# A change to a kernel

A Trainium2 kernel in raw Bass. Each change is traced through the code before it is run; then its result is given, and at the end why.

## The inputs

From the reference program:

~~~python
D_MODEL = 1024
BATCH = 1
SEQ = 256
DEPTH = 1
CHUNK = 64
D_CONV = 512
CONV_WIDTH = 31
N_HEADS = 8
HEAD_DIM = 64
D_ATTN = N_HEADS * HEAD_DIM
D_MIX = D_CONV + D_ATTN
Q_BLOCK = 128
D_FF = 2816
EPS = 1e-6
N_IN = 2 * D_CONV + 3 * D_ATTN + N_HEADS
DEPTH_2 = 2
PLE_DIM = 256
N_A_LAYERS = DEPTH_2 // 2
N_B_LAYERS = DEPTH_2 - N_A_LAYERS
GDN_HEADS = 8
GDN_HEAD_DIM = 128
GDN_WIDTH = GDN_HEADS * GDN_HEAD_DIM
CONV_WIDTH_2 = 4
GDN_CHUNK = 64
SB_HEADS = 8
SB_HEAD_DIM = 128
SB_WIDTH = SB_HEADS * SB_HEAD_DIM
SB_BLOCK = 128
FFN_HIDDEN = -(-8 * D_MODEL // (3 * 256)) * 256
_drawn_inputs = setup_inputs
def setup_inputs(seed=0):
    out = dict(first_inputs(seed))
    for name, value in second_inputs(seed + 1).items():
        if name != "x":
            out[name + "_2"] = value
    return out
def setup_inputs(seed=0):
    import zlib
    import numpy as np
    out = dict(_drawn_inputs(seed))
    spreads = {}
    factors = {'conv_ln_b': 4.036,
     'ffn2_norm': 3.006,
     'ln_mix_2': 3.091,
     'ln_ffn_2': 3.456,
     'ln_ple_2': 8.0,
     'gdn_norm_2': 5.851,
     'kv_norm_2': 5.529,
     'k_norm_2': 8.0,
     'sb_q_norm_2': 8.0}
    for name, (base, spread) in spreads.items():
        noise = np.random.default_rng([zlib.crc32(name.encode()), seed]).standard_normal(out[name].shape)
        drawn = base * np.exp(spread * noise) if base else spread * noise
        out[name] = __import__('jax').numpy.asarray(drawn.astype(out[name].dtype))
    for name, factor in factors.items():
        out[name] = (out[name] * factor).astype(out[name].dtype)
    return out
~~~

## The kernel

This version passes the check below. Parts that the changes do not touch are left out, as marked.

~~~python
from contextlib import ExitStack
import math
import concourse.bass as bass
from concourse import mybir
F32 = mybir.dt.float32
F32R = mybir.dt.float32r
ALU = mybir.AluOpType
ACT = mybir.ActivationFunctionType
AX_X = mybir.AxisListType.X
P = 128
EPS = 1e-6
BIG = 1e30
def build_program(nc, a, out):
    SEQ, D = a["x"].shape[1:]
    NT = SEQ // P
# ... lines 16 to 20 left out
    TAPS = a["conv_w"].shape[1]
# ... lines 22 to 25 left out
    HG = H2 // 4
# ... lines 27 to 32 left out
    PE_TAPS = 6
# ... lines 34 to 88 left out
    with ExitStack() as ctx:
# ... lines 90 to 92 left out
        def sem(name):
            if name not in made:
                made[name] = ctx.enter_context(nc.semaphore(name))
            return made[name]
# ... lines 97 to 107 left out
        bank = [ctx.enter_context(nc.psum_tensor(f"bank{i}", [P, 512], F32)) for i in range(8)]
# ... lines 109 to 113 left out
        with ExitStack() as lent:
            core_hi, core_lo = (lent.enter_context(nc.sbuf_tensor(n, [P, KD * SEQ], F32)) for n in ("core_hi", "core_lo"))
        xThi = sb("xThi", [P, KD, SEQ], F32R)
        xTlo = sb("xTlo", [P, KD, SEQ], F32R)
# ... lines 118 to 130 left out
        attn_gain = sb("attn_gain", [P, DC])
        forget_b = sb("forget_b", [P, H1])
        narrow = sb("narrow", [P, KD, 24])
        narrow_m = sb("narrow_m", [P, KD, 2, H1], F32R)
        narrow_g = sb("narrow_g", [P, KD, 2, 2 * H2], F32R)
        fold_m = sb("fold_m", [2 * H1, H1])
        fold_g = sb("fold_g", [4 * H2, 2 * H2])
        a_log = sb("a_log", [P, H2])
        dt_bias = sb("dt_bias", [P, H2])
        head_gain = sb("head_gain", [P, 3, P])
        GDNG, KG, QG = range(3)
        def region(always, *turns):
            got = []
            with ExitStack() as phase:
                got += [phase.enter_context(nc.sbuf_tensor(n, s, d)) for n, s, d in always]
                for specs in turns:
                    with ExitStack() as turn:
                        got += [turn.enter_context(nc.sbuf_tensor(n, s, d)) for n, s, d in specs]
            return got
        hThi, hTlo, hnat, silu, p_in, pThi, pTlo, pp, gate_s, row_chan, row_tap, row_tap4 = region(
            [("hThi", [P, KF, SEQ], F32R), ("hTlo", [P, KF, SEQ], F32R),
             ("hnat", [P, 2, NT, 256], F32), ("silu", [P, 2, NT, 256], F32)],
            [("p_in", [P, NT, PLE], F32), ("pThi", [P, 2, SEQ], F32R), ("pTlo", [P, 2, SEQ], F32R),
             ("pp", [P, NT, D], F32), ("gate_s", [P, NT, D], F32)],
            [("row_chan", [CT, P], F32), ("row_tap", [TAPS, DC], F32), ("row_tap4", [W4, QKV * P], F32)])
        (u, gs, y, a_nat, ln_row, qz, kz, v1, mask1, mask_r, ident_r, diag, zf, zfe, lf, cumx, p2, pT1, nmx, rsum, rinv, yA,
         yst, yms, yrs, y_nat, flT, c_sums, c_nmean, c_ssq, c_var, c_rstd) = region([
            ("u", [P, CT, PAD + SEQ], F32), ("gs", [P, CT, SEQ], F32), ("y", [P, CT, SEQ], F32),
            ("a_nat", [P, NT, DC], F32), ("ln_row", [P, 3, DC], F32),
            ("qz", [P, H1, SEQ], F32), ("kz", [P, H1, SEQ], F32), ("v1", [P, NT, DC], F32),
            ("mask1", [P, P], F32), ("mask_r", [P, P], F32R), ("ident_r", [P, P], F32R), ("diag", [P, CT * PE_TAPS, P], F32),
            ("zf", [P, NT, H1], F32), ("zfe", [P, NT, H1], F32),
            ("lf", [P, NT, H1], F32), ("cumx", [P, NT, H1 // 2, D1 + 1], F32),
            ("p2", [P, 2, 384], F32), ("pT1", [P, 2, 384], F32), ("nmx", [P, H1, NT], F32),
            ("rsum", [P, NT, H1], F32), ("rinv", [P, NT, H1], F32), ("yA", [P, NT, DC], F32),
            ("yst", [P, NT], F32), ("yms", [P, NT], F32), ("yrs", [P, NT], F32),
            ("y_nat", [P, NT, DC], F32), ("flT", [2 * H1, SEQ], F32), ("c_sums", [P, NT], F32), ("c_nmean", [P, NT], F32),
            ("c_ssq", [P, 2, NT], F32), ("c_var", [P, 2, NT], F32), ("c_rstd", [P, 2, NT], F32)])
# ... lines 169 to 175 stand in the diff
             ("dg", [P, 4, P], F32), ("dec", [P, 4, P], F32), ("AT", [P, HG, 4, P], F32),
# ... lines 177 to 183 stand in the diff
            ("vs", [P, NT, D], F32), ("kn", [P, NT, D], F32), ("xThi2", [P, KD, SEQ], F32R), ("xTlo2", [P, KD, SEQ], F32R),
            ("skT", [P, H2, SEQ], F32), ("sqT", [P, H2, SEQ], F32), ("sab", [P, H2, 384], F32), ("sq_s", [P, D], F32),
            ("smask", [P, 384], F32), ("sbig", [P, P], F32),
            ("neg_tri", [P, P], F32), ("neg_one", [P, P], F32), ("kss", [P, 2, NT, H2], F32), ("kms", [P, 2, NT, H2], F32),
            ("krs", [P, 2, NT, H2], F32)])
        def units(flat, n):
            return [flat[:, i * 512:(i + 1) * 512].rearrange("p (h c) -> p h c", h=4) for i in range(n)]
        flat = {name: x.rearrange("p a b -> p (a b)") for name, x in
                (("xs", xs[:]), ("u4", u4[:]), ("y4", y4[:]))}
        v0, c0, c1, x0, qk1 = (units(v_or_TU, HG), units(core_hi, 2 * HG), units(core_lo, HG), units(flat["xs"], 2 * HG),
                               units(flat["y4"], HG))
        A_, QK = [AT[:, g] for g in range(HG)] + x0[:HG], [QKT[:, g] for g in range(HG)] + qk1
        U, T = x0[HG:] + c0[:HG], [dg[:]] + c0[HG:] + c1[:1]
        Y = [flat["u4"][:, i * 256:(i + 1) * 256] for i in range(2 * HG)]
        UNITS = NT * HG
        vn = sq4[:, 0:2, :].rearrange("p a t -> p (a t)").rearrange("p (h c) -> p h c", h=4)
        vne = sq4[:, 2:4, :].rearrange("p a t -> p (a t)").rearrange("p (h c) -> p h c", h=4)
        DEC = (dec, vne)
        VN, VNE, R2, TQ = (vn, v0[0]), (vne, v0[1]), (dg, dec), units(flat["u4"], HG)
        o2 = xs
        G_, GL, ROWA, ROWQ, COL, CKS, CQS, CVN, BETA, TMP = range(10)
        raw_in = [sem(f"raw_in{i}") for i in range(RAW)]
        w_hi, w_half, w_lo, w_used = sem("w_hi"), sem("w_half"), sem("w_lo"), sem("w_used")
        def out_bank(t, h):
            return bank[(6, 7, 2, 3)[2 * t + h]]
        arrived, total = [], [0] * RAW
        for w, pieces in enumerate(slots):
            if w >= 2:
                total[w % RAW] += 16 * len(pieces)
            arrived.append(total[w % RAW])
        def ahead(follows):
            return {"up1": 3, "up2": 3, "up3": 3, "ple_g0": 4, "kv": 4, "ple_g1": 4}.get(follows, 2)
        FIRST, PIECES = 2, 4
        def split_done(w, piece=PIECES - 1):
            return PIECES * w + piece + 1 if w < FIRST else w + 1 + FIRST * (PIECES - 1)
        HALVED = sorted(first[x] + i for x in ("mix", "up1", "gdn", "up2", "ple_g0", "kv", "up3", "ple_g1")
                        for i in range(1, ahead(x)))
# ... lines 221 to 239 left out
        def _(sp):
# ... lines 241 to 289 left out
            for t in range(NT):
                for b in range(2):
                    c = slice(b * 512, (b + 1) * 512)
# ... lines 293 to 305 left out
        def _(act):
# ... lines 307 to 312 left out
            def split(n):
                while split_to[0] < min(n, NSLOT):
# ... lines 315 to 318 left out
                    act.activation(whi[w % SPLIT][:], raw[w % RAW][:], ACT.Copy).then_inc(w_hi, 1)
                    split_to[0] += 1
            def norm_sum(n, t, ready, value):
# ... lines 322 to 336 left out
                for b in range(2):
                    c = slice(b * 512, (b + 1) * 512)
                    if b:
                        act.wait_ge(ready, value)
                    ins = act.activation(junk[:, c], X[:, t, c], ACT.Square, scale=1.0 / ROOT_D, accum_out=sumsq[:, 2 * n + t, b:b + 1])
                ins.then_inc(sem("norm_ss"), 1)
            def turn_hi(name, t, dst=None, halves=range(2)):
                dst = dst or xThi
                for b in halves:
                    act.wait_ge(sem("turn_T"), 4 * turn(name) + 2 * t + b + 1)
                    act.activation(dst[:, 4 * b:4 * b + 4, t * P:(t + 1) * P],
                                   bank[4 + b][:].rearrange("p (k c) -> p k c", k=4),
                                   ACT.Copy).then_inc(sem("turn_hi"), 1)
# ... lines 350 to 364 left out
            def ffn(f):
                def hidden_hi(j):
                    act.wait_ge(sem("ffn_T"), NBLK * f + j + 1)
                    act.activation(hThi[:, 2 * j:2 * j + 2, :], bank[4 + j % 2][:].rearrange("p (k c) -> p k c", k=2),
                                   ACT.Copy).then_inc(sem("ffn_hi"), 1)
                for j in range(NBLK):
                    s = up_slot(f, j)
                    beside = f >= 2 and j == BESIDE
                    if f >= 2 and j == BESIDE - 2:
                        act.wait_ge(sem("p_T"), f - 1)
                        act.activation(pThi[:].rearrange("p k t -> p (k t)"), bank[6][:], ACT.Copy).then_inc(sem("p_hi"), 1)
                    if beside:
                        e = first[f"ple_p{f - 2}"]
                        split(e + SPLIT)
                        for t in range(NT):
                            act.wait_ge(*((sem("pp_mm0"), f - 1) if t == 0 else (w_used, e + 1)))
                            for h in range(2):
                                ins = act.activation(pp[:, t, h * 512:(h + 1) * 512], bank[6 + h][:], ACT.Copy)
# ... lines 383 to 399 left out
                    if f == 0 and j == 4:
                        act.wait_ge(sem("consts_in"), 16 * N_LOADS)
                        act.activation(narrow_m[:, :, 0, :], narrow[:, :, 0:H1], ACT.Copy)
                        act.activation(narrow_g[:, :, 0, :], narrow[:, :, H1:], ACT.Copy).then_inc(did("narrow_hi"), 1)
                split(first[f"down{f}"] + SPLIT)
                hidden_hi(NBLK - 1)
            def mixer1():
# ... lines 407 to 409 left out
                for t in range(NT):
                    ins = act.activation(a_nat[:, t, :], bank[t][:], ACT.Copy)
                ins.then_inc(did("m_a"), 1)
                act.wait_ge(*once("m_flx"))
                act.activation(flT[:], bank[6][0:2 * H1, 0:SEQ], ACT.Copy).then_inc(did("m_flT"), 1)
                def diagonals(taps):
                    for k in taps:
                        for c in range(CT):
                            ins = act.activation(diag[:, CT * k + c, :], ident[:], ACT.Copy,
                                                 scale=tap[:, c, TAPS - PE_TAPS + k:TAPS - PE_TAPS + k + 1])
# ... lines 420 to 434 left out
                for i in range(2):
                    for r in range(2):
                        rows = slice(r * D1, (r + 1) * D1)
                        ins = act.activation(qz[rows, 4 * i + r:4 * i + r + 3:2, :],
                                             bank[4 + i][rows, :].rearrange("p (c t) -> p c t", c=2), ACT.Copy, scale=D1 ** -0.5)
# ... lines 440 to 442 left out
                act.activation(cumx[:, :, :, 0], z6[:, :, :, 1], ACT.Copy)
                act.activation(cumx[:, :, :, D1], z6[:, :, :, 0], ACT.Copy).then_inc(did("m_cum_in"), 1)
                split(s + 7 + SPLIT)
                act.activation(ident_r[:], ident[:], ACT.Copy)
                act.activation(mask_r[:], mask1[:], ACT.Copy)
                diagonals(range(PE_TAPS // 2, PE_TAPS)).then_inc(did("m_diag1"), 1)
                split(s + 8 + SPLIT)
                for i in range(2):
                    for r in range(2):
                        rows = slice(r * D1, (r + 1) * D1)
                        ins = act.activation(kz[rows, 4 * i + r:4 * i + r + 3:2, :],
                                             bank[i][rows, :].rearrange("p (c t) -> p c t", c=2), ACT.Copy)
                ins.then_inc(did("m_k"), 1)
                act.wait_ge(*once("m_cumT"))
                for i in range(2):
                    for r in range(2):
                        row = slice((1 - r) * D1, (1 - r) * D1 + 1)
                        ins = act.activation(kz[row, 4 * i + r:4 * i + r + 3:2, :],
                                             bank[4 + i][row, :].rearrange("p (c t) -> p c t", c=2), ACT.Copy)
# ... lines 462 to 465 left out
                for t in range(NT):
                    ins = act.activation(v1[:, t, :], bank[2 + t][:], ACT.Copy)
                ins.then_inc(did("m_v"), 1)
                for h in range(H1 + 2):
                    if h == 3:
                        split(s + 10 + SPLIT)
                    if h < H1:
# ... lines 473 to 475 left out
                        for t in range(NT):
                            c = slice(0, P) if t == 0 else slice(P, 384)
# ... lines 478 to 480 left out
                    if h >= 2:
# ... lines 482 to 485 left out
                        act.activation(pT1[:, g % 2, :], bank[4 + g % 2][:, 0:384], ACT.Copy).then_inc(sem("at_pT"), 1)
                act.preload_act_table(ACT.Silu)
                def attention_hi(t):
                    act.wait_ge(sem("a_T"), t + 1)
                    act.activation(xThi[:, CT:KD, t * P:(t + 1) * P], bank[4 + t][:].rearrange("p (k c) -> p k c", k=4),
                                   ACT.Copy).then_inc(sem("a_hi"), 1)
# ... lines 492 to 494 left out
                for t in range(NT):
                    act.wait_ge(sem("c_T"), t + 1)
                    act.activation(y_nat[:, t, :], bank[t][:], ACT.Copy, accum_out=c_sums[:, t:t + 1]).then_inc(sem("c_sum"), 1)
# ... lines 498 to 512 left out
                for t in range(NT):
                    act.wait_ge(sem("c_outT"), t + 1)
                    act.activation(xThi[:, 0:CT, t * P:(t + 1) * P], bank[t][:].rearrange("p (k c) -> p k c", k=4),
                                   ACT.Copy).then_inc(sem("c_hi"), 1)
                split(last_group("mix_out") + SPLIT)
            def mixer2():
# ... lines 519 to 525 left out
                act.activation(abT, bank[7][0:4 * H2, 0:SEQ], ACT.Copy).then_inc(did("g_abT"), 1)
# ... lines 527 to 542 left out
                for b in range(6):
                    split(s + 2 * b + 1 + SPLIT)
                    if b == 5:
                        act.wait_ge(sem("g_ss"), 4)
                        step(act.activation(lkq[:].rearrange("p t h -> p (t h)"), bank[6][:, 0:4 * H2], ACT.Ln, bias=eps_col[:, 0:1]))
                        act.activation(lkq[:], lkq[:], ACT.Copy, scale=-0.5).then_inc(did("g_lkq"), 1)
# ... lines 549 to 551 left out
                        for g in range(HG):
                            act.wait_ge(sem("g_kn"), g + 1)
                            act.activation(knat[:, 4 * g:4 * g + 4, :].rearrange("p h c -> p (h c)"), bank[4 + g][:], ACT.Copy)\
# ... lines 555 to 558 left out
                    for i in range(2):
                        ins = act.activation(u4[:, 2 * i:2 * i + 2, PAD4:], bank[2 * (b % 2) + i][:].rearrange("p (c t) -> p c t", c=2),
                                             ACT.Copy)
                    ins.then_inc(sem("g_u"), 1)
                    if b == 1:
                        act.wait_ge(*once("g_cum"))
                        act.activation(vec[:, G_:GL + 1, :, :].rearrange("p v t h -> p (v t h)"), bank[7][:, 320:320 + 4 * H2], ACT.Copy)\
                        .then_inc(did("g_cum_in"), 1)
                        act.wait_ge(*once("g_masks"))
                        act.activation(gident_r[:], ident[:], ACT.Copy)
                        act.activation(gmask_r[:], maskT[:], ACT.Copy).then_inc(did("g_mask_r"), 1)
                    if b == 5:
                        decay(0)
                    split(s + 2 * b + 2 + SPLIT)
                    if b == 5:
                        for n in range(1, UNITS):
                            decay(n)
                    act.wait_ge(sem("g_conv"), 4 * W4 * (b + 1))
                    dst = qkT[:, 4 * b:4 * b + 4, :] if b < 4 else vT[:, 4 * (b - 4):4 * (b - 4) + 4, :]
                    ins = act.activation(dst, y4[:], ACT.Silu)
                    if b < 4:
                        step(ins)
                        if b:
                            act.wait_ge(sem("g_ss"), b)
                        act.activation(sq4[:], dst, ACT.Square).then_inc(sem("g_sq"), 1)
                    else:
                        ins.then_inc(sem("g_v"), 1)
                act.wait_ge(w_used, s + 14)
                for t in range(NT):
                    ins = act.activation(sg[:, t, 512:], bank[t][:], ACT.Copy)
                ins.then_inc(sem("g_gate"), 1)
                for n in range(UNITS, 2 * UNITS):
                    decay(n)
                split(s + 14 + SPLIT)
                act.wait_ge(sem("g_gate"), 2)
                act.activation(sg[:, :, 512:], sg[:, :, 512:], ACT.Silu).then_inc(sem("g_silu"), 1)
                act.wait_ge(*once("g_vexp"))
                for q in range(UNITS):
                    t, g = q // HG, q % HG
                    act.wait_ge(sem("g_vn"), q + 1)
                    for h in range(4):
                        ins = act.activation(bv[:, t, (4 * g + h) * P:(4 * g + h + 1) * P], bank[4 + q][:, h * P:(h + 1) * P], ACT.Copy,
                                             scale=vec[:, BETA, t, 4 * g + h:4 * g + h + 1])
# ... lines 602 to 608 stand in the diff
                    if g == HG - 1:
                        ins.then_inc(sem("g_oss"), 1)
                for g in range(HG):
                    act.wait_ge(sem("r_vn"), g + 1)
                    act.activation(VN[g][:].rearrange("p h c -> p (h c)"), bank[g][:], ACT.Copy).then_inc(sem("r_vn_in"), 1)
                for g in range(HG):
                    act.wait_ge(sem("r_S"), g + 1)
                    act.activation(S[:, 4 * g:4 * g + 4, :].rearrange("p h c -> p (h c)"), bank[4 + g][:], ACT.Copy)\
                        .then_inc(sem("r_S_in"), 1)
                for g in range(HG):
                    act.wait_ge(sem("r_o"), g + 1)
                    head_squares(0, g, lambda h: bank[2 + g][:, (h % 4) * P:(h % 4 + 1) * P])
                for g in range(HG):
                    act.wait_ge(sem("r_vn"), HG + g + 1)
                    act.activation(VN[g][:].rearrange("p h c -> p (h c)"), bank[6 + g][:], ACT.Copy).then_inc(sem("r_vn_in"), 1)
                turn_hi("gdn", 0)
                for g in range(HG):
                    act.wait_ge(sem("r_o1"), g + 1)
                    head_squares(1, g, lambda h: o2[:, 1, h * P:(h + 1) * P])
                turn_hi("gdn", 1)
                split(last_group("gdn_out") + SPLIT)
            def embed(i, m_before, n):
                norm(n, m_before, f"ple_g{i}")
                m = WIDE.index(f"ple_g{i}")
                split(last_group(f"ple_g{i}") + SPLIT)
                def gate(t):
                    for h in range(2):
                        wait_wide(act, m, t, h)
                        act.activation(gate_s[:, t, h * 512:(h + 1) * 512], out_bank(t, h)[:], ACT.Sigmoid).then_inc(sem("gate_s"), 1)
                return gate
            def mixer3(gate):
                s = first["kv"]
                def evacuate(b, dst):
                    for t in range(NT):
                        ins = act.activation(dst[:, t, (b % 2) * 512:(b % 2 + 1) * 512], bank[2 * (b % 2 if b < 4 else 0) + t][:],
                                             ACT.Copy)
                    ins.then_inc(sem("s_kqv"), 1)
# ... lines 646 to 652 left out
                def turned_heads(i, b, dst):
                    for t in range(NT):
                        act.wait_ge(sem("s_kT"), 4 * i + 2 * b + t + 1)
                        act.activation(dst[:, 4 * b:4 * b + 4, t * P:(t + 1) * P],
                                       bank[4 + t][:].rearrange("p (k c) -> p k c", k=4), ACT.Copy).then_inc(sem("s_kT_in"), 1)
                def exp_abs(heads):
# ... lines 659 to 661 left out
                    for h in heads:
                        act.wait_ge(sem("sb_abs"), h + 1)
                        act.activation(sab[:, h, :], sab[:, h, :], ACT.Exp, scale=-1.0).then_inc(sem("sb_exp"), 1)
# ... lines 665 to 711 left out
                for pair in range(H2 // 2):
# ... lines 713 to 715 left out
                    act.activation(xs[:, :, pair * 256:(pair + 1) * 256].rearrange("p t (h c) -> p h t c", h=2),
                                   z_bank(2 * pair)[:].rearrange("p (h t c) -> p h t c", h=2, t=2), ACT.Copy)\
# ... lines 718 to 721 left out
            def piece_hi(w, k):
                c = slice(k * 512, (k + 1) * 512)
                act.wait_ge(piece_in(w, k), 16)
                act.activation(whi[w][:, c], raw[w][:, c], ACT.Copy).then_inc(w_hi, 1)
            def first_hi(t, b):
                act.wait_ge(sem("turn_T"), 2 * t + b + 1)
                act.activation(xThi[:, 4 * b:4 * b + 4, t * P:(t + 1) * P], bank[4 + b][:].rearrange("p (k c) -> p k c", k=4),
                               ACT.Copy).then_inc(sem("turn_hi"), 1)
# ... lines 730 to 764 left out
        def _(pool):
# ... lines 766 to 770 left out
            def select(ap, cmp, fill, base, pattern, by_partition):
                return pool.affine_select(out=ap, in_=ap, compare_op=cmp, fill=fill, base=base, pattern=pattern,
                                          channel_multiplier=by_partition)
# ... lines 774 to 778 left out
            select(ident[:], ALU.not_equal, 1.0, 0, [[-1, P]], 1)
            select(upto[:], ALU.is_ge, 0.0, 0, [[1, P]], -1).then_inc(did("consts"), 1)
            pool.memset(fold_m[:], 0.0)
            step(pool.memset(fold_g[:], 0.0))
            for i in range(2):
                select(fold_m[:], ALU.not_equal, 1.0, -i * H1, [[-1, H1]], 1)
                ins = select(fold_g[:], ALU.not_equal, 1.0, -2 * i * H2, [[-1, 2 * H2]], 1)
# ... lines 786 to 790 left out
                step(pool.tensor_scalar(mean, sums, 1.0 / width, EPS, ALU.mult, ALU.add))
                pool.tensor_tensor(dst, mean, half[:, 0:sums.shape[-1]], ALU.pow).then_inc(sem(names[1]), 1)
            def norm(n, tiles=range(NT)):
                for t in tiles:
                    c = slice(2 * n + t, 2 * n + t + 1)
                    if n == 0:
                        root(rstd[:, c], meansq[:, c], sumsq[:, c, 0], D, ("norm_ss", "norm_rstd"), nth(n, t))
                        continue
                    pool.wait_ge(sem("norm_ss"), nth(n, t))
                    step(pool.tensor_scalar(meansq[:, c], sumsq[:, 2 * n + t, 0:1], sumsq[:, 2 * n + t, 1:2], EPS, ALU.add, ALU.add))
                    pool.tensor_tensor(rstd[:, c], meansq[:, c], half[:, 0:1], ALU.pow).then_inc(sem("norm_rstd"), 1)
            def mixer1():
                norm(1)
                pool.wait_ge(w_used, first["mix"])
                pool.memset(u[:, :, 0:PAD], 0.0).then_inc(did("m_zero_u"), 1)
                step(pool.memset(mask1[:], 0.0))
                select(mask1[:], ALU.is_ge, -BIG, 0, [[-1, P]], 1)
                pool.memset(kz[:], 0.0)
                pool.memset(cumx[:], 0.0)
                step(pool.memset(qz[:], 0.0))
                pool.memset(qz[0:1, 1:H1:2, :], -1.0)
                pool.memset(qz[D1:D1 + 1, 0:H1:2, :], -1.0).then_inc(did("m_minus"), 1)
                for t in range(NT):
                    root(yrs[:, t:t + 1], yms[:, t:t + 1], yst[:, t:t + 1], DC, ("a_ss", "a_rs"), t + 1)
                for i, name in enumerate(("c_ss", "c_rms")):
                    for t in range(NT):
                        root(c_rstd[:, i, t:t + 1], c_var[:, i, t:t + 1], c_ssq[:, i, t:t + 1], DC, (name, "c_rs"), t + 1)
            def mixer2():
                for t in range(NT):
                    norm(FINAL, (t,))
                    pool.wait_ge(sem("norm_rstd"), nth(FINAL, t))
                    c = slice(2 * FINAL + t, 2 * FINAL + t + 1)
                    step(pool.tensor_scalar(final_sq[:, t:t + 1], rstd[:, c], rstd[:, c], 1.0 / D, ALU.mult, ALU.mult))
                    c = slice(2 * FINAL + 2 + t, 2 * FINAL + 2 + t + 1)
                    pool.wait_ge(sem("norm_ss"), nth(FINAL + 1, t))
                    step(pool.tensor_scalar(meansq[:, c], sumsq[:, c, 0], final_sq[:, t:t + 1], EPS, ALU.mult, ALU.add))
                    pool.tensor_tensor(rstd[:, c], meansq[:, c], half[:, 0:1], ALU.pow).then_inc(sem("norm_rstd"), 1)
# ... lines 828 to 833 stand in the diff
                step(pool.memset(v, -1.0))
                step(select(v, ALU.is_ge, 0.0, 0, [[-2, 64], [0, 1]], 1))
                select(v, ALU.is_ge, 0.0, 0, [[2, 64], [0, 1]], -1)
                select(maskT[:], ALU.is_ge, -BIG, 0, [[1, P]], -1)
                views = [lvl[:, l - 1, :].rearrange("p (i j) -> p i j", j=2 ** l) for l in range(1, 6)]
                for i, v in enumerate(views):
                    b = 2 ** (i + 1)
                    ins = select(v, ALU.is_ge, 0.0, -b, [[-2 * b, 64 // b], [0, b]], 1)
                step(ins)
                for i, v in enumerate(views):
                    b = 2 ** (i + 1)
                    ins = select(v, ALU.is_ge, 0.0, 2 * b - 1, [[2 * b, 64 // b], [0, b]], -1)
                ins.then_inc(did("g_masks"), 1)
                pool.wait_ge(*once("g_zero"))
                for t in range(NT):
                    root(ors[:, t, :], oms[:, t, :], oss[:, t, :], P, ("g_oss", "g_ors"), t + 1)
            def mixer3():
                norm(7)
                pool.wait_ge(w_used, first["kv"])
                pool.memset(smask[:], 1.0)
                pool.memset(sbig[:], 0.0)
                pool.memset(neg_one[:], -1.0)
                step(pool.memset(neg_tri[:], -1.0))
                for c in (0, 2 * P):
                    select(smask[:, c:c + P], ALU.is_ge, 0.0, -1, [[1, P]], -1)
                select(sbig[:], ALU.is_ge, -BIG, -1, [[1, P]], -1)
                select(neg_tri[:], ALU.is_ge, 0.0, 0, [[-1, P]], 1).then_inc(did("s_masks"), 1)
                for i in range(2):
                    for b in range(2):
                        for t in range(NT):
                            h = slice(4 * b, 4 * b + 4)
                            root(krs[:, i, t, h], kms[:, i, t, h], kss[:, i, t, h], P, ("s_kss", "s_krs"), 4 * i + 2 * b + t + 1)
            norm(0)
            mixer1()
            norm(2)
            mixer2()
            norm(5)
            norm(6)
            mixer3()
            norm(9)
            norm(10)
        @block.vector
        def _(dve):
            split_to = [FIRST]
# ... lines 878 to 882 left out
            def split(n):
                while split_to[0] < min(n, NSLOT):
                    w = split_to[0]
                    dve.wait_ge(w_hi, split_done(w))
                    if w in HALVED:
                        c = slice(0, SLOT // 2)
                        dve.tensor_tensor(wlo[w % SPLIT][:, c], raw[w % RAW][:, c], whi[w % SPLIT][:, c].bitcast(F32),
                                          ALU.subtract).then_inc(w_half, 1)
                    c = slice(SLOT // 2 if w in HALVED else 0, SLOT)
# ... lines 892 to 894 left out
            def norm_scale(n, t):
# ... lines 896 to 903 left out
                for b in range(2):
                    part = slice(b * 512, (b + 1) * 512)
                    dve.scalar_tensor_tensor(out=xs[:, t, part], in0=X[:, t, part], scalar=rstd[:, c:c + 1], in1=gain[n % 2][:, part],
                                             op0=ALU.mult, op1=ALU.mult).then_inc(sem("turn_in"), 1)
            def turn_lo(name, t, hi=None, lo=None):
                hi, lo = hi or xThi, lo or xTlo
                for b in range(2):
                    dve.wait_ge(sem("turn_hi"), 4 * turn(name) + 2 * t + b + 1)
                    part = (slice(None), slice(4 * b, 4 * b + 4), slice(t * P, (t + 1) * P))
# ... lines 913 to 926 left out
            def residual(name, scale):
                m = WIDE.index(name)
                def add(t):
                    for h in range(2):
                        wait_wide(dve, m, t, h)
                        dve.scalar_tensor_tensor(
                            out=X[:, t, h * 512:(h + 1) * 512], in0=out_bank(t, h)[:], scalar=scale,
# ... lines 934 to 975 left out
            def mixer1():
                s = first["mix"]
                taps = [0]
                def convolve(n):
                    for k in range(taps[0], min(taps[0] + n, TAPS - PE_TAPS)):
                        for c in range(CT):
                            src = u[:, c, k:k + SEQ]
# ... lines 983 to 1002 left out
                step(dve.tensor_tensor(zf[:], bank[6][:, SEQ:SEQ + NT * H1].rearrange("p (t h) -> p t h", t=NT),
# ... lines 1004 to 1061 left out
            def mixer2():
                s = first["gdn"]
                def log_decay():
                    dve.wait_ge(*once("g_ab"))
                    z7 = bank[7][:, SEQ:SEQ + 4 * H2].rearrange("p (t h) -> p t h", t=NT)
# ... lines 1067 to 1083 left out
                def decayed(n):
# ... lines 1085 to 1088 left out
                    dve.tensor_tensor((A_ + QK)[n], bank[6 + n % 2][:].rearrange("p (h c) -> p h c", h=4), DEC[n % 2][:], ALU.mult)\
                       .then_inc(sem("g_AQ"), 1)
                def paired(q):
                    dve.wait_ge(sem("g_AQ"), q + 1)
                    dve.tensor_tensor(U[q], A_[q], pair[:].unsqueeze(1).broadcast_to([P, 4, P]), ALU.mult).then_inc(sem("i_pair"), 1)
                def unit_diagonal(q):
                    dve.wait_ge(sem("i_pair"), q + 1)
                    dve.tensor_tensor(U[q], U[q], ident[:].unsqueeze(1).broadcast_to([P, 4, P]), ALU.add).then_inc(sem("i_one"), 1)
                def first_T(q):
                    dve.wait_ge(sem("i_one"), q + 1)
                    dve.transpose(T[q].rearrange("p h c -> p (h c)"), U[q].rearrange("p h c -> p (h c)")).then_inc(sem("i_T0"), 1)
# ... lines 1100 to 1106 left out
                for b in range(6):
# ... lines 1108 to 1122 left out
                    for k in range(W4):
                        for c in range(4):
                            w, src = tap4[:, 4 * b + c, k:k + 1], u4[:, c, k:k + SEQ]
# ... lines 1126 to 1154 left out
                for l in range(1, 6):
                    b, n = 2 ** l, UNITS * (l - 1)
                    for q in range(UNITS):
                        dve.wait_ge(sem("i_Y"), n + q + 1)
                        dve.tensor_tensor(Y[q].rearrange("p (h i j) -> p h i j", h=4, j=b),
# ... lines 1160 to 1164 left out
                    for q in range(UNITS + 1):
                        if q < UNITS:
                            v = T[q].rearrange("p h (i j) -> p (h i) j", j=2 * b)[:, :, 0:b]
# ... lines 1168 to 1170 left out
                        if q:
                            dve.wait_ge(sem("i_T"), n + q)
                            if l < 5:
                                ins = dve.transpose(U[q - 1].rearrange("p h c -> p (h c)"), T[q - 1].rearrange("p h c -> p (h c)"))
                            else:
                                for r in (0, 64):
                                    ins = dve.transpose(U[q - 1][r:r + 32, :, r + 32:r + 64], T[q - 1][r + 32:r + 64, :, r:r + 32])
                            ins.then_inc(sem("i_U"), 1)
                split(s + 14 + SPLIT)
                for q in range(UNITS):
                    dve.wait_ge(sem("i_Z"), UNITS * 5 + q + 1)
                    dve.tensor_tensor(U[q][0:64, :, 64:], U[q][0:64, :, 64:], bank[q][0:64, 0:256].rearrange("p (h c) -> p h c", h=4),
# ... lines 1183 to 1197 left out
                def gated(t, head):
                    dve.wait_ge(sem("g_ors"), t + 1)
                    for h in range(H2):
                        c = slice(h * P, (h + 1) * P)
# ... lines 1202 to 1219 left out
            def embed(i, n):
# ... lines 1221 to 1223 left out
                def add_gated(t):
                    dve.wait_ge(sem("pp_in"), 2 * i + t + 1)
                    for b in range(2):
                        c = slice(b * 512, (b + 1) * 512)
# ... lines 1228 to 1287 left out
            def piece_lo(w, k):
                c = slice(k * 512, (k + 1) * 512)
                dve.wait_ge(w_hi, split_done(w, k))
                dve.tensor_tensor(wlo[w][:, c], raw[w][:, c], whi[w][:, c].bitcast(F32), ALU.subtract).then_inc(w_lo, 1)
            def first_scale(t, b):
                c = slice(b * 512, (b + 1) * 512)
# ... lines 1294 to 1297 left out
            def first_lo(t, b):
                part = (slice(None), slice(4 * b, 4 * b + 4), slice(t * P, (t + 1) * P))
# ... lines 1300 to 1350 left out
        def _(pe):
# ... lines 1352 to 1430 left out
            def block_cols(s, src, banks, k_ready=None, halfway=None):
                tiles = [slice(0, SEQ)] if k_ready is None else [slice(t * P, (t + 1) * P) for t in range(NT)]
                for t, tok in enumerate(tiles):
                    for h in range(2):
# ... lines 1435 to 1440 left out
                        for k in range(4):
                            for c in range(4):
                                at = k * 512 + c * P
                                off = (c % 2) * SEQ
# ... lines 1445 to 1450 left out
            def narrow_cols(psum, weights, n):
                for k in range(KD):
                    both = weights[:, k].rearrange("p i n -> p (i n)")
                    pe.matmul(psum[0:2 * n, 0:SEQ], both, xThi[:, k, :], start=k == 0, stop=False, skip_group_check=True)
                    ins = pe.matmul(psum[0:n, 0:SEQ], weights[:, k, 0, :], xTlo[:, k, :], start=False, stop=k == KD - 1,
# ... lines 1456 to 1467 left out
            def ffn(f):
                def hidden_T(j):
# ... lines 1470 to 1472 left out
                    for k in range(2):
                        for t in range(NT):
                            ins = pe.transpose(bank[4 + j % 2][:, k * SEQ + t * P:k * SEQ + (t + 1) * P],
# ... lines 1476 to 1540 left out
            def mixer1():
# ... lines 1542 to 1549 left out
                for c in range(CT):
                    for t in range(NT):
                        off = (c % 2) * SEQ + t * P
# ... lines 1553 to 1556 left out
                folded(bank[6], SEQ, flT, fold_m, H1).then_inc(did("m_fl"), 1)
# ... lines 1558 to 1565 left out
                for j in range(H1 // 2):
                    for t in range(NT):
                        off = (j % 2) * SEQ + t * P
# ... lines 1569 to 1572 left out
                def scores(h):
# ... lines 1574 to 1576 left out
                    for t in range(NT):
                        c = slice(0, P) if t == 0 else slice(P, 384)
                        d = slice(0, P) if t == 0 else slice(2 * P, 384)
# ... lines 1580 to 1596 left out
                for i in range(2, H1 + 3):
# ... lines 1598 to 1609 left out
                    if i >= 3:
# ... lines 1611 to 1614 left out
                        o = slice(h * D1, (h + 1) * D1)
# ... lines 1616 to 1645 left out
            def mixer2():
                s = first["gdn"]
                def squares(b):
                    pe.wait_ge(sem("g_sq"), b + 1)
                    for c in range(4):
                        for t in range(NT):
                            col = t * 2 * H2 + 4 * b + c
                            ins = pe.matmul(bank[6][:, col:col + 1], sq4[:, c, t * P:(t + 1) * P], ones[:, 0:1], start=True, stop=True)
                    ins.then_inc(sem("g_ss"), 1)
                def gate_logits():
                    pe.wait_ge(*once("g_abT"))
                    folded(bank[7], SEQ, abT, fold_g, 2 * H2).then_inc(did("g_ab"), 1)
# ... lines 1658 to 1677 left out
                                ins = pe.transpose(bank[4 + g][:, h * P:(h + 1) * P], qkT[:, H2 + 4 * g + h, 0:P], ident[:])
                            ins.then_inc(sem("g_kn"), 1)
                def decay(n):
                    q, i = n % UNITS, n // UNITS
                    t, g = q // HG, q % HG
                    tok = slice(t * P, (t + 1) * P)
                    row, kq = bank[4 + n % 2], bank[6 + n % 2]
                    if n >= 2:
                        pe.wait_ge(sem("g_dec"), n - 1)
                    pe.matmul(row[:].rearrange("p (h c) -> p h c", h=4), gident_r[:], gmask_r[:].unsqueeze(1).broadcast_to([P, 4, P]),
                              start=True, stop=False, skip_group_check=True)
                    for h in range(4):
                        ins = pe.matmul(row[:, h * P:(h + 1) * P], vec[:, ROWA + i, t, 4 * g + h:4 * g + h + 1].broadcast_to([P, P]),
                                        ident[:], start=False, stop=True, skip_group_check=True)
                    ins.then_inc(sem("g_row"), 1)
                    if n >= 2:
                        pe.wait_ge(sem("g_AQ"), n - 1)
                    off = 0 if i else H2
                    for h in range(4):
                        ins = pe.matmul(kq[:, h * P:(h + 1) * P], qkT[:, H2 + 4 * g + h, tok], qkT[:, off + 4 * g + h, tok],
                                        start=True, stop=True)
                    ins.then_inc(sem("g_kq"), 1)
                def values(q):
                    t, g = q // HG, q % HG
                    pe.wait_ge(sem("g_AQ"), 2 * UNITS)
                    for h in range(4):
                        ins = pe.transpose(bank[4 + q][:, h * P:(h + 1) * P], vT[:, 4 * g + h, t * P:(t + 1) * P], ident[:])
                    ins.then_inc(sem("g_vn"), 1)
                pe.wait_ge(sem("g_knat"), HG)
                pe.wait_ge(*once("g_vec"))
                pe.wait_ge(*once("g_mask_r"))
                pe.wait_ge(sem("g_u"), 5)
                block_rows(s + 12, xT, [bank[0], bank[1]], beside=lambda h, t: decay(NT * h + t))
                for n in range(UNITS, 2 * UNITS):
                    decay(n)
                pe.wait_ge(sem("g_u"), 6)
                pe.wait_ge(sem("g_gate"), 2)
# ... lines 1715 to 1726 stand in the diff
                            values(HG * (l - 2) + q)
                    for q in range(UNITS):
                        pe.wait_ge(*((sem("i_one"), q + 1) if l == 1 else (sem("i_U"), n + q + 1 - UNITS)))
                        pe.wait_ge(*((sem("i_Y_in"), n + q + 1) if l < 6 else (sem("i_Y6"), q + 1)))
                        for h in range(4):
                            c = slice(h * 64, (h + 1) * 64)
# ... lines 1733 to 1739 stand in the diff
                    for h in range(4):
                        ins = pe.matmul(psum[:, h * P:(h + 1) * P], lhs(h), rhs(h), start=True, stop=True)
                    return ins
                for g in range(HG):
                    pe.wait_ge(sem("i_T"), UNITS * 5 + g + 1)
                    pe.wait_ge(sem("g_bv"), g + 1)
                    heads(bank[g], lambda h: U[g][:, h, :], lambda h: bv[:, 0, (4 * g + h) * P:(4 * g + h + 1) * P])\
                        .then_inc(sem("r_vn"), 1)
                def first_out(g):
                    pe.wait_ge(sem("i_T"), UNITS * 5 + 2 + g + 1)
                    pe.wait_ge(sem("r_vn_in"), g + 1)
                    heads(bank[2 + g], lambda h: QK[g][:, h, :], lambda h: VN[g][:, h, :]).then_inc(sem("r_o"), 1)
                first_out(0)
                for g in range(HG):
                    pe.wait_ge(sem("r_vne"), g + 1)
                    heads(bank[4 + g], lambda h: knat[:, 4 * g + h, :], lambda h: VNE[g][:, h, :]).then_inc(sem("r_S"), 1)
                for g in range(1, HG):
                    first_out(g)
                pe.wait_ge(sem("i_T"), UNITS * 6)
                for g in range(HG):
                    pe.wait_ge(sem("r_S_in"), g + 1)
                    heads(bank[6 + g], lambda h: qkT[:, H2 + 4 * g + h, last], lambda h: S[:, 4 * g + h, :]).then_inc(sem("r_kS"), 1)
                for g in range(HG):
                    heads(bank[g], lambda h: qkT[:, 4 * g + h, last], lambda h: S[:, 4 * g + h, :]).then_inc(sem("r_qS"), 1)
                for g in range(HG):
                    pe.wait_ge(sem("r_r"), g + 1)
                    heads(bank[6 + g], lambda h: U[HG + g][:, h, :], lambda h: R2[g][:, h, :]).then_inc(sem("r_vn"), 1)
                turn_T("gdn", 0)
                for g in range(HG):
                    pe.wait_ge(sem("r_vn_in"), HG + g + 1)
                    heads(bank[2 + g], lambda h: QK[HG + g][:, h, :], lambda h: VN[g][:, h, :]).then_inc(sem("r_o"), 1)
            def one_tile_first(name, beside=3):
                def ready(i, t):
                    if i % 2 == 0:
                        turned(name, t, i // 2)
                    if (i, t) == (beside, 0):
                        turn_T(name, 1)
                return ready
            def p_turn(i):
                pe.wait_ge(sem("p_in"), 32 * (i + 1))
                for k in range(2):
                    for t in range(NT):
                        ins = pe.transpose(bank[6][:, k * SEQ + t * P:k * SEQ + (t + 1) * P], p_in[:, t, k * P:(k + 1) * P], ident[:])
# ... lines 1783 to 1792 left out
            def mixer3():
# ... lines 1794 to 1805 left out
                def scores(heads):
                    for h in heads:
                        z = z_bank(h)
                        pe.matmul(z[:, 0:SEQ], skT[:, h, 0:P], sqT[:, h, :], start=True, stop=False, skip_group_check=True)
                        pe.matmul(z[:, SEQ:384], skT[:, h, P:], sqT[:, h, P:], start=False, stop=False, skip_group_check=True)\
                          .then_inc(sem("sb_z"), 1)
                def suffix(h):
                    z, sp_ = z_bank(h), sab[:, h, :]
                    pe.wait_ge(sem("sb_sp"), h + 1)
                    pe.matmul(z[:, 0:SEQ], neg_tri[:], sp_[:, 0:SEQ], start=False, stop=False, skip_group_check=True)
                    pe.matmul(z[:, P:SEQ], neg_one[:], sp_[:, SEQ:], start=False, stop=True, skip_group_check=True)
                    pe.matmul(z[:, SEQ:384], neg_tri[:], sp_[:, SEQ:], start=False, stop=False, skip_group_check=True)
                    pe.matmul(z[:, 0:P], ident[:], sbig[:], start=False, stop=True, skip_group_check=True)
                    pe.matmul(z[:, SEQ:384], ident[:], sbig[:], start=False, stop=True, skip_group_check=True)\
                      .then_inc(sem("sb_sfx"), 1)
                def output(h):
                    pe.wait_ge(sem("sb_w"), h + 1 + (h % 2 == 0))
                    o, c = z_bank(h - h % 2), (h % 2) * SEQ
                    v = [vs[:, t, h * P:(h + 1) * P] for t in range(NT)]
                    pe.matmul(o[:, c:c + P], sab[:, h, 0:P], v[0], start=True, stop=True)
                    pe.matmul(o[:, c + P:c + SEQ], sab[:, h, P:SEQ], v[0], start=True, stop=False)
                    pe.matmul(o[:, c + P:c + SEQ], sab[:, h, SEQ:], v[1], start=False, stop=True).then_inc(sem("sb_pv"), 1)
# ... lines 1828 to 1892 left out
            def first_block():
                for t in range(NT):
                    for h in range(2):
                        pe.wait_ge(sem("turn_lo"), 2 * t + h + 1)
                        for k in range(4):
# ... lines 1898 to 1902 left out
                            at = slice(k * 512, (k + 1) * 512)
# ... lines 1904 to 1946 left out
~~~

## The check

Each version is built for the chip and then run in the instruction-level simulator with its race detector on. The run must end, and the outputs must be finite and agree with the reference within bounds. A version can fail by a data race, a semaphore race, a deadlock, NaN or inf, wrong values, a read of memory that it has not written, or a refusal by the build. The simulator fills memory that was never written with NaN and refuses most reads of bytes that still belong to an earlier tile.

## Change 1, to the kernel above

~~~diff
--- before.py
+++ after.py
@@ -169,7 +169,7 @@
         LNG, LNB, ONG = range(3)
         aff = xs[:, :, DC:]
         (qkT, sg, zab, eab, gl, lkq, vec, knat, bv, dg, dec, AT, QKT, pair, lvl, maskT, gident_r, gmask_r, S, oss, oms, ors, v_or_TU, u4, y4,
-         sq4) = region(
+         sq4, lower) = region(
             [("qkT", [P, 2 * H2, SEQ], F32), ("sg", [P, NT, D], F32), ("zab", [P, NT, 2 * H2], F32),
              ("eab", [P, NT, 2 * H2], F32), ("gl", [P, NT, 2 * H2], F32), ("lkq", [P, NT, 2 * H2], F32),
              ("vec", [P, 10, NT, H2], F32), ("knat", [P, H2, P], F32), ("bv", [P, NT, D], F32),
@@ -177,7 +177,7 @@
              ("QKT", [P, HG, 4, P], F32), ("pair", [P, P], F32), ("lvl", [P, 5, 64], F32), ("maskT", [P, P], F32), ("gident_r", [P, P], F32R), ("gmask_r", [P, P], F32R), ("S", [P, H2, P], F32),
              ("oss", [P, NT, H2], F32), ("oms", [P, NT, H2], F32), ("ors", [P, NT, H2], F32),
              ("v_or_TU", [P, H2 * SEQ], F32), ("u4", [P, 4, PAD4 + SEQ], F32), ("y4", [P, 4, SEQ], F32),
-             ("sq4", [P, 4, SEQ], F32)])
+             ("sq4", [P, 4, SEQ], F32), ("lower", [P, 1], F32)])
         abT = dg[0:4 * H2, 0:2, :].rearrange("p a b -> p (a b)")
         vT = v_or_TU[:].rearrange("p (h t) -> p h t", h=H2)
         (vs, kn, xThi2, xTlo2, skT, sqT, sab, sq_s, smask, sbig, neg_tri, neg_one, kss, kms, krs) = region([
@@ -602,7 +602,8 @@
                     ins.then_inc(sem("g_bv"), 1)
                 for q in range(UNITS):
                     act.wait_ge(sem("i_Y"), UNITS * 5 + q + 1)
-                    act.activation(Y[q][64:], bank[q][64:, 0:256], ACT.Copy).then_inc(sem("i_Y6"), 1)
+                    act.activation(Y[q].rearrange("p (h c) -> p h c", h=4), bank[q][:].rearrange("p (h c) -> p h c", h=4)[:, :, 0:64],
+                                   ACT.Copy, scale=lower[:]).then_inc(sem("i_Y6"), 1)
                 def head_squares(t, g, head):
                     for h in range(4 * g, 4 * g + 4):
                         ins = act.activation(bv[:, 0, h * P:(h + 1) * P], head(h), ACT.Square, accum_out=oss[:, t, h:h + 1])
@@ -828,6 +829,8 @@
                 pool.wait_ge(w_used, first["gdn"])
                 pool.memset(u4[:, :, 0:PAD4], 0.0).then_inc(did("g_zero"), 1)
                 pool.memset(maskT[:], 0.0)
+                pool.memset(lower[0:64], 0.0)
+                pool.memset(lower[64:], 1.0)
                 pool.memset(pair[:], 0.0)
                 step(pool.memset(lvl[:], 1.0))
                 v = pair[:].rearrange("p (i j) -> p i j", j=2)[:, :, 1:2]
@@ -1715,12 +1718,10 @@
                 pe.wait_ge(sem("g_v"), 2)
                 for l in range(1, 7):
                     b, n = 2 ** l, UNITS * (l - 1)
-                    k = slice(0, P if l < 6 else 64)
                     for q in range(UNITS):
                         pe.wait_ge(*((sem("i_T0"), q + 1) if l == 1 else (sem("i_T"), n + q + 1 - UNITS)))
                         for h in range(4):
-                            c = slice(0, P if l < 6 else 64)
-                            ins = pe.matmul(bank[q][:, h * c.stop:(h + 1) * c.stop], A_[q][k, h, :], T[q][k, h, c], start=True, stop=True)
+                            ins = pe.matmul(bank[q][:, h * P:(h + 1) * P], A_[q][:, h, :], T[q][:, h, :], start=True, stop=True)
                         ins.then_inc(sem("i_Y"), 1)
                     if l in (2, 3):
                         for q in range(HG):
@@ -1733,7 +1734,7 @@
                             if l < 6:
                                 ins = pe.matmul(bank[q][:, c], U[q][:, h, :], Y[q][:, c], start=True, stop=True)
                             else:
-                                ins = pe.matmul(bank[q][0:64, c], Y[q][64:, c], U[q][64:, h, 64:], start=True, stop=True)
+                                ins = pe.matmul(bank[q][0:64, c], Y[q][:, c], U[q][:, h, 64:], start=True, stop=True)
                         ins.then_inc(sem("i_Z"), 1)
                 last = slice(P, 2 * P)
                 def heads(psum, lhs, rhs):
~~~

### Trace

1. The hunks, in order.
- Hunks 1 and 2: a new SBUF tensor `lower`, `[P, 1]` F32, joins the region of the second mixer.
- Hunk 3 (ScalarE): the level-6 evacuation now writes all 128 partitions of `Y[q]`. It reads `bank[q]` as `[P, 4, 128][:, :, 0:64]` with pointer `scale=lower[:]` and still increments `i_Y6`.
- Hunk 4 (GpSimd): two memsets, `lower[0:64]` to 0.0 and `lower[64:]` to 1.0, between the memsets of `maskT` and `pair`.
- Hunk 5 (TensorE): the first product at level 6 becomes 128 rows by 128 columns per head, at `bank[q][:, h*128:(h+1)*128]`, incrementing `i_Y`.
- Hunk 6 (TensorE): the second product at level 6 contracts over 128 partitions of `Y[q]` and `U[q]` instead of 64..127, incrementing `i_Z`.

2. Sizes and space. H2 = 8, HG = 2, NT = 2, UNITS = 4, so q covers banks 0..3. `lower` adds 4 bytes a partition plus padding. The total cannot be formed from the printed lines, so no sum is made.

3. Legality. The ScalarE input has steps (128, 1) and counts (4, 64), reaching column 3*128+63 = 447 of 512. The output `Y[q]` is 256 columns, viewed as 4 by 64, so the shapes match. A `[128,1]` fp32 SBUF scale is a legal pointer operand. The hunk 5 outputs span columns 0..511 in four pieces of 128, inside one bank. In hunk 6 lhsT is `[128, 64]`, rhs is `[128, 64]` and the output is `[64, 64]` on partitions 0..63. The GpSimd memsets target SBUF and start at partitions 0 and 64.

4. Who writes `lower` before ScalarE reads it? The memsets precede `step(pool.memset(lvl[:], 1.0))`, and the last select increments `g_masks`. ScalarE executes `act.wait_ge(*once("g_masks"))` at `b == 1`, well before the hunk 3 loop. The Trainium skill, GPSIMD Engine Reference, says each Q7 core serves its own 16 partitions and starts the next instruction as soon as it finishes its share, and an instruction completes when all eight cores are done. The warning there concerns reading partitions written by another core, and a memset reads nothing. The two memsets cover disjoint partitions. ScalarE therefore reads 0.0 and 1.0.

5. Do those memsets overwrite bytes an earlier phase still uses? The region aliases the first mixer's and the feed-forward's tensors. The memsets follow `pool.wait_ge(w_used, first["gdn"])`, an increment that the weight consumer makes with the last slot before this mixer. `lower` sits directly after `sq4`, at a new offset. Which earlier tensor shares it depends on the allocator. That wait is the printed guard, and it marks progress past the earlier phases.

6. Values of the first product at l = 6. Old: out[m, n] = sum over k<64 of A[k, m]·T[k, n], n<64, rows m≥64 kept. New: the sum runs over k<128, and columns n<64 are taken. The extra term is the sum over k≥64 of A[k, m]·T[k, n], n<64, so it needs T[64:, 0:64] = 0.
- T starts as `dve.transpose(T[q], U[q])`. The Trainium skill, VectorE: DVE Perf Modes, says this transposes each 32×32 block in place. `U = A_ * pair + ident` keeps only the diagonal pairs, so block [64:, 0:64] is written as zeros.
- Levels 1..5 update T through `[:, :, 0:b]` of groups of 2b, with `Y` masked by `lvl`. For b = 32, `lvl` is nonzero where p − 64i − 32 ≥ 0 and 64i + 63 − p ≥ 0. For p≥64 that leaves i = 1 only. Z = U.T·Y with U block diagonal within 64, so rows ≥64 get nonzero values only in group i = 1, columns 64..95. Columns 0..63 receive zeros. The update itself, lines 1168 to 1170, is left out.
The extra term vanishes, provided A is finite. Levels 1..5 already read all of `A_[q]` and `T[q]` with `k = slice(0, P)`.

7. Ordering for the wider hunk 5 access. At l = 6, n = 20. The matmul for q waits `i_T` ≥ 17 + q, the level-5 update of `T[q]`, which also ends the VectorE read of `bank[q]`. The footprint in the bank and in `T[q]` equals that of l<6. VectorE's level-5 transpose only reads `T`. For q = 0 `i_Y` reaches 21, for q = 3 it reaches 24, matching `UNITS * 5 + q + 1`. No wait was removed; only `k` and `c` went, and `c` is redefined as `slice(h * 64, (h + 1) * 64)` before its next use.

8. Does the new ScalarE write to `Y[q][0:64]` race with TensorE? Its last reader is the level-5 second product, issued before the level-6 first product. The Trainium skill, TensorE: Matmul & The Clock Gate, states that matmuls start and end in program order. The wait `i_Y` ≥ 21 + q thus follows that read. The VectorE write of `Y[q]` at level 5 was awaited by TensorE through `i_Y_in` ≥ 17 + q. Rows 0..63 of the bank are written by the full matmul with `start=True` and are finite, so the product with 0.0 is zero and not NaN.

9. Second product at l = 6. out[m, n] = sum over k of Y[k, m]·U[k, 64+n]. The rows k<64 contribute 0·U[k, 64+n]. Is `U[q][0:64, :, 64:]` written and finite? `paired` and `unit_diagonal` write the whole of `U[q]`, and full transposes at l<5 rewrite it. The level-5 transposes write [0:32, 32:64] and [64:96, 96:128], before `i_U` ≥ 17 + q, which TensorE awaits. The block holds zeros, and the sum equals the old one.

10. The new read of `U[q][0:64, :, 64:]` against VectorE's later write of that same block. That write is preceded by `dve.wait_ge(sem("i_Z"), UNITS * 5 + q + 1)`, and `i_Z` sits on the last of the four matmuls for q, values 21..24. The write follows the read.

11. Bank conflicts. TensorE writes `bank[q][0:64]` only after `i_Y6` ≥ q + 1, which ScalarE raises when its single read of the bank completes. VectorE reads the bank after `i_Z`. `i_Y6` has one incrementing engine in order and four increments as before. ScalarE's earlier neighbour writes `bv` from banks 4..7 and shares nothing with the new copy.

12. Weighing. No step found an unordered pair, an unwritten read or a changed value. The riskiest new accesses are the ScalarE read of `lower`, closed by `act.wait_ge(*once("g_masks"))`, and the TensorE read of `U[q][0:64, :, 64:]`, closed by the `i_Z` wait. The residual risk is SBUF space and the aliasing of `lower`, neither computable here. The version is expected to pass.

Verdict before the run: it passes the check (chance of passing: 85 in 100).

### Result

The version failed with a data race.

~~~text
RaceCondition: Serialization hazard (Pool instruction with Q7 core 4 writing SBUF partitions 64-79 then Pool instruction with Q7 core 0 writing SBUF partitions 64-79): the earlier instruction is Pool instruction #62 and engine Pool is only synchronized with Pool instructions through #59 when the current instruction issues; two Q7 cores both reading, or both writing, the same 16 SBUF partitions at the same time can corrupt data and hang the Pool engine (seen on trn2 hardware). Make the Pool engine wait for the earlier instruction's completion before it issues the current one.
Earlier instruction:
I-2475 :  PL Memset out=[dt.float32@maskT_set:[[128, 128], [1, 128]]] mode=Const constant=0 
Current instruction:
I-2477 :  PL Memset out=[dt.float32@lower_set+64:[[1, 64], [1, 1]]] mode=Const constant=1065353216 
~~~

## Trying a fix

The message pairs two Pool memsets. The earlier, #62 (I-2475), clears `maskT` from partition 0, so Q7 core 4 writes partitions 64-79. The current one, I-2477, is `pool.memset(lower[64:], 1.0)`. Q7 cores are counted from the operand's start partition, here 64, so core 0 writes the same 64-79. Pool is synchronized only through #59, because no `step` stands between them. Step 4 compared only the two `lower` memsets and assumed fixed core ownership. Change 1's line `pool.memset(lower[64:], 1.0)` set it off. A repair can keep each core on its own partitions. Filling all of `lower` with 1.0 and clearing rows below 64 by a `select` from partition 0 does so. The select belongs beside the `maskT` one, after the existing steps, which order it after its memset. A step before the upper memset alone would leave the `pair` memset exposed next.

~~~diff
--- before.py
+++ after.py
@@ -830,6 +830,5 @@
                 pool.memset(u4[:, :, 0:PAD4], 0.0).then_inc(did("g_zero"), 1)
                 pool.memset(maskT[:], 0.0)
-                pool.memset(lower[0:64], 0.0)
-                pool.memset(lower[64:], 1.0)
+                pool.memset(lower[:], 1.0)
                 pool.memset(pair[:], 0.0)
                 step(pool.memset(lvl[:], 1.0))
@@ -839,4 +838,5 @@
                 select(v, ALU.is_ge, 0.0, 0, [[2, 64], [0, 1]], -1)
                 select(maskT[:], ALU.is_ge, -BIG, 0, [[1, P]], -1)
+                select(lower[:], ALU.is_ge, 0.0, -64, [[0, 1]], 1)
                 views = [lvl[:, l - 1, :].rearrange("p (i j) -> p i j", j=2 ** l) for l in range(1, 6)]
                 for i, v in enumerate(views):
~~~

Both writes of `lower` now start at partition 0, so each core keeps its own 16 partitions beside the neighbouring memsets. The select keeps 1.0 where p - 64 >= 0 and fills 0.0 below, and the later `step(ins)` and `g_masks` cover it before ScalarE reads. The instruction count and the space stay the same. The remaining risk is a fault the early stop hid, in the aliasing of `lower` or in the wider level-6 products; the trace's ordering and zero-block arguments make that unlikely. Chance of passing: 88 in 100.

The patched version passed the check.

The run confirms that starting both writes of `lower` at partition 0 removes the reported hazard and keeps the values within bounds, though the patched version was not run on a chip. It cures the fault through the operand start, which keeps each core on its own partitions, not through an added wait. It gives up no part of the change. The printed code shows no other place to mend. The memset and the select were tested only together.

## Why change 1 failed

The rule comes from the message: two Q7 cores must not both write, or both read, the same 16 SBUF partitions at once. The two tensors in the message are different ones, so sharing a tensor is not needed. Before the change, the neighbouring printed memsets in `mixer2` all started at partition 0. The offset start on `qz` in `mixer1` follows `step(pool.memset(qz[:], 0.0))`, which likely waits out the full-width writes; the body of `step` is left out. The message reports the hazard as seen on trn2 hardware.

The trace in hindsight. Step 4 went wrong: "a memset reads nothing. The two memsets cover disjoint partitions." The first half sets aside a hazard that two writes also meet. The second looks at the two new memsets alone and not at the full-width memsets before and after them. The claim that each core runs its instructions in order holds, but that order does not help when two different cores write the same partitions. The step also took a core's partitions as fixed. They are counted from the operand's start partition, so in the memset of `lower[64:]` core 0 writes partitions 64-79. The conclusion that ScalarE therefore reads 0.0 and 1.0 does not follow, because the message says that such writes can corrupt data.

Step 3 noted that the memsets "start at partitions 0 and 64" and treated that as legality only. The printed code showed the contrast: the other printed GpSimd instructions in `mixer2` start at partition 0, and the printed offset start on `qz` comes after a `step`.

Step 12's "No step found an unordered pair" inherited the gap. The counts in steps 7 to 10 (17 + q, 21..24) recount correctly, and the patched version passed with those wider accesses unchanged.

To carry over. When a change adds a GpSimd compute instruction, count the Q7 cores from the start partition of its operands and compare them with those of the GpSimd instructions before and after it, even where the tensors differ. Where two different cores would both write, or both read, the same 16 partitions, either put a wait for the earlier instruction's completion, or an explicit drain, between them or, where the two instructions touch different bytes, choose start partitions that give those partitions to the same core.
